# A change to a kernel

A Trainium2 kernel in Tile. Each change is traced through the code before it is run; then its result is given, and at the end why.

## The reference

~~~python
import jax, jax.numpy as jnp
from jax import lax
import numpy as np
D_MODEL = 1024
BATCH = 1
SEQ = 256
DEPTH = 2
CHUNK = 64
D_POOL = D_MODEL // 4
POOL_WINDOWS = (2, 4, 8, 16)
N_POOL_GROUPS = len(POOL_WINDOWS)
POOL_GROUP = D_POOL // N_POOL_GROUPS
D_GMLP = 3 * D_MODEL // 8
GMLP_HEADS = 4
GMLP_HEAD_DIM = D_GMLP // GMLP_HEADS
GMLP_BLOCK = 128
D_CONV = D_MODEL - D_POOL - D_GMLP
CONV_WIDTH = 31
D_MIX = D_POOL + D_GMLP + D_CONV
D_IN = D_POOL + 2 * D_GMLP + 2 * D_CONV
D_FF = 2816
N_EXPERTS = 8
TOP_K = 2
D_FF_EXPERT = 3584
N_DENSE = (DEPTH + 1) // 2
N_MOE = DEPTH // 2
EPS = 1e-6
kernel_name = "hybrid_pool_gmlp_conv_moe_trunk"
def rms_norm(x, g):
    xf = x.astype(jnp.float32)
    y = xf * lax.rsqrt(jnp.mean(xf * xf, axis=-1, keepdims=True) + EPS)
    return (y * g.astype(jnp.float32)).astype(x.dtype)
def layer_norm(x, g, b):
    xf = x.astype(jnp.float32)
    mu = jnp.mean(xf, axis=-1, keepdims=True)
    var = jnp.mean(jnp.square(xf - mu), axis=-1, keepdims=True)
    y = (xf - mu) * lax.rsqrt(var + EPS)
    return (y * g.astype(jnp.float32) + b.astype(jnp.float32)).astype(x.dtype)
def pool_mixer(a, w, scale):
    B, S, _ = a.shape
    af = a.astype(jnp.float32)
    csum = jnp.cumsum(af, axis=1)
    t = jnp.arange(1, S + 1, dtype=jnp.float32)
    outs = []
    for gi, win in enumerate(POOL_WINDOWS):
        sl = slice(gi * POOL_GROUP, (gi + 1) * POOL_GROUP)
        c = csum[..., sl]
        c_prev = jnp.pad(c[:, :-win], ((0, 0), (win, 0), (0, 0)))
        mean = (c - c_prev) / jnp.minimum(t, float(win))[None, :, None]
        outs.append(mean - af[..., sl])
    y = jnp.stack(outs, axis=2).astype(a.dtype)
    y = jnp.einsum('bsgc,gcd->bsgd', y, w).reshape(B, S, D_POOL)
    return y * scale
def gmlp_mixer(u, v, g, ws, b):
    B, S, _ = u.shape
    v = rms_norm(v, g)
    n_blk = S // GMLP_BLOCK
    vb = v.reshape(B, n_blk, GMLP_BLOCK, GMLP_HEADS, GMLP_HEAD_DIM)
    ci = jnp.arange(GMLP_BLOCK) // CHUNK
    mask = ci[:, None] >= ci[None, :]
    ws_m = jnp.where(mask[None], ws, jnp.zeros_like(ws))
    z = jnp.einsum('hij,bnjhc->bnihc', ws_m, vb) + b.T[None, None, :, :, None]
    return u * z.reshape(B, S, D_GMLP)
def conv_module(val, gate, w_dw, b_dw, ln_g, ln_b, w_pw, b_pw):
    h = val * jax.nn.sigmoid(gate)
    h = lax.conv_general_dilated(
        h, w_dw[:, None, :], window_strides=(1,),
        padding=((CONV_WIDTH - 1, 0),),
        dimension_numbers=('NWC', 'WIO', 'NWC'),
        feature_group_count=D_CONV) + b_dw
    h = jax.nn.silu(layer_norm(h, ln_g, ln_b))
    return h @ w_pw + b_pw
def swiglu(h, wg, wu, wd):
    return (jax.nn.silu(h @ wg) * (h @ wu)) @ wd
def moe_swiglu(h, router, wg, wu, wd):
    B, S, D = h.shape
    t = h.reshape(B * S, D)
    logits = t.astype(jnp.float32) @ router.astype(jnp.float32)
    top_v, top_i = lax.top_k(logits, TOP_K)
    top_w = jax.nn.softmax(top_v, axis=-1)
    gates = jnp.sum(jax.nn.one_hot(top_i, N_EXPERTS, dtype=jnp.float32)
                    * top_w[..., None], axis=1)
    out = jnp.zeros_like(t)
    for e in range(N_EXPERTS):
        out = out + gates[:, e:e + 1].astype(t.dtype) * swiglu(t, wg[e], wu[e], wd[e])
    return out.reshape(B, S, D)
def setup_inputs(seed: int = 0) -> dict:
    key = jax.random.key(seed)
    k = jax.random.split(key, 26)
    f32 = jnp.float32
    nrm = lambda kk, shape, s: jax.random.normal(kk, shape, f32) * s
    return {
        "x": nrm(k[0], (BATCH, SEQ, D_MODEL), 1.0),
        "norm1_g": 1.0 + nrm(k[1], (DEPTH, D_MODEL), 0.05),
        "w_in": nrm(k[2], (DEPTH, D_MODEL, D_IN), D_MODEL ** -0.5),
        "pool_w": nrm(k[3], (DEPTH, N_POOL_GROUPS, POOL_GROUP, POOL_GROUP), POOL_GROUP ** -0.5),
        "pool_scale": 1.0 + nrm(k[4], (DEPTH, D_POOL), 0.1),
        "gm_norm_g": 1.0 + nrm(k[5], (DEPTH, D_GMLP), 0.05),
        "gm_ws": nrm(k[6], (DEPTH, GMLP_HEADS, GMLP_BLOCK, GMLP_BLOCK), 0.5 * GMLP_BLOCK ** -0.5),
        "gm_b": 1.0 + nrm(k[7], (DEPTH, GMLP_HEADS, GMLP_BLOCK), 0.1),
        "conv_dw_w": nrm(k[8], (DEPTH, CONV_WIDTH, D_CONV), CONV_WIDTH ** -0.5),
        "conv_dw_b": nrm(k[9], (DEPTH, D_CONV), 0.02),
        "conv_ln_g": 1.0 + nrm(k[10], (DEPTH, D_CONV), 0.05),
        "conv_ln_b": nrm(k[11], (DEPTH, D_CONV), 0.02),
        "conv_pw_w": nrm(k[12], (DEPTH, D_CONV, D_CONV), D_CONV ** -0.5),
        "conv_pw_b": nrm(k[13], (DEPTH, D_CONV), 0.02),
        "w_out": nrm(k[14], (DEPTH, D_MIX, D_MODEL), D_MIX ** -0.5),
        "norm2_g": 1.0 + nrm(k[15], (DEPTH, D_MODEL), 0.05),
        "ffn_wg": nrm(k[16], (N_DENSE, D_MODEL, D_FF), D_MODEL ** -0.5),
        "ffn_wu": nrm(k[17], (N_DENSE, D_MODEL, D_FF), D_MODEL ** -0.5),
        "ffn_wd": nrm(k[18], (N_DENSE, D_FF, D_MODEL), D_FF ** -0.5),
        "moe_router": nrm(k[19], (N_MOE, D_MODEL, N_EXPERTS), D_MODEL ** -0.5),
        "moe_wg": nrm(k[20], (N_MOE, N_EXPERTS, D_MODEL, D_FF_EXPERT), D_MODEL ** -0.5),
        "moe_wu": nrm(k[21], (N_MOE, N_EXPERTS, D_MODEL, D_FF_EXPERT), D_MODEL ** -0.5),
        "moe_wd": nrm(k[22], (N_MOE, N_EXPERTS, D_FF_EXPERT, D_MODEL), D_FF_EXPERT ** -0.5),
        "final_g": 1.0 + nrm(k[23], (D_MODEL,), 0.05),
    }
def reference(x, norm1_g, w_in, pool_w, pool_scale, gm_norm_g, gm_ws, gm_b,
              conv_dw_w, conv_dw_b, conv_ln_g, conv_ln_b, conv_pw_w, conv_pw_b,
              w_out, norm2_g, ffn_wg, ffn_wu, ffn_wd,
              moe_router, moe_wg, moe_wu, moe_wd, final_g):
    splits = [D_POOL, D_POOL + D_GMLP, D_POOL + 2 * D_GMLP,
              D_POOL + 2 * D_GMLP + D_CONV]
    for l in range(DEPTH):
        h = rms_norm(x, norm1_g[l])
        p = h @ w_in[l]
        a, u, v, cv, cg = jnp.split(p, splits, axis=-1)
        ya = pool_mixer(a, pool_w[l], pool_scale[l])
        yb = gmlp_mixer(u, v, gm_norm_g[l], gm_ws[l], gm_b[l])
        yc = conv_module(cv, cg, conv_dw_w[l], conv_dw_b[l], conv_ln_g[l],
                         conv_ln_b[l], conv_pw_w[l], conv_pw_b[l])
        x = x + jnp.concatenate([ya, yb, yc], axis=-1) @ w_out[l]
        h = rms_norm(x, norm2_g[l])
        if l % 2 == 0:
            j = l // 2
            x = x + swiglu(h, ffn_wg[j], ffn_wu[j], ffn_wd[j])
        else:
            j = l // 2
            x = x + moe_swiglu(h, moe_router[j], moe_wg[j], moe_wu[j], moe_wd[j])
    return rms_norm(x, final_g)
_drawn_inputs = setup_inputs
def setup_inputs(seed=0):
    import zlib
    import numpy as np
    out = dict(_drawn_inputs(seed))
    spreads = {}
    factors = {}
    for name, (base, spread) in spreads.items():
        noise = np.random.default_rng([zlib.crc32(name.encode()), seed]).standard_normal(out[name].shape)
        drawn = base * np.exp(spread * noise) if base else spread * noise
        out[name] = __import__('jax').numpy.asarray(drawn.astype(out[name].dtype))
    for name, factor in factors.items():
        out[name] = (out[name] * factor).astype(out[name].dtype)
    return out
~~~

## The kernel

This version passes the check below. Parts that the changes do not touch are left out, as marked.

~~~python
from collections import deque
from contextlib import ExitStack
import numpy as np
import concourse.bass as bass
import concourse.tile as tile
from concourse import mybir
from concourse._compat import with_exitstack
F32 = mybir.dt.float32
F32R = mybir.dt.float32r
I32 = mybir.dt.int32
AF = mybir.ActivationFunctionType
ALU = mybir.AluOpType
AX = mybir.AxisListType
P = 128
D = 1024
S = 256
NT = 2
DEPTH = 2
KD = D // P
DC = 384
NCT = DC // P
HEADS = 4
HD = DC // HEADS
CW = 31
DPOOL = 256
DFF = 2816
NFC = DFF // 256
E = 8
DFE = 3584
NEC = DFE // 512
EPS = 1e-6
QW = 1024
WINDOWS = (2, 4, 8, 16)
HALO = 16
GROUPS = (("c0", 256), ("c1", 256), ("c2", 256), ("a", DPOOL), ("v", DC), ("u", DC))
LOOKAHEAD = 4
RAW = 2048
NRAW = 14
HALF = 64
QUARTER = 32
CAP = HALF + QUARTER
POOLED = 'vvvppppppvppvvvvppvvpp'
ZQ = 3
NSIDE = 12
FILL = [(11, 0), (4, 0), (1, 0), (21, 0), (0, 0), (0, 0), (18, 7), (0, 13), (0, 3), (11, 13), (1, 0), (0, 0), (0, 0), (0, 0), (3, 0), (6, 0), (99, 99)]
PC_DW = 0
PC_DWB = PC_DW + NCT * CW
PC_LNG = PC_DWB + NCT
PC_LNB = PC_LNG + NCT
PC_PWB = PC_LNB + NCT
PC_PS = PC_PWB + NCT
PC_GMB = PC_PS + 2
PC_N = PC_GMB + HEADS
CC_ID = 0
CC_TRI = CC_ID + P
CC_IOTA = CC_TRI + P
CC_LT = CC_IOTA + P
CC_N = CC_LT + E * E
CM_F = 0
CM_H = CM_F + 4 * P
CM_P = CM_H + 4 * HALO
CM_N = CM_P + 4 * HALO
class Stream:
    def __init__(self, load, split, chunks, slots):
        self.load, self.split = load, split
        self.pieces, self.units = [], []
        for ap, sizes, *more in chunks:
            whole = bool(more and more[0])
            per = more[1] if len(more) > 1 else max(1, RAW // max(sizes))
            at = 0
            for j in range(0, len(sizes), per):
                group = sizes[j:j + per]
                off = 0
                for n in group:
                    self.units.append((len(self.pieces), off, n, off + n == sum(group), whole))
                    off += n
                b, at0 = (ap, at) if len(ap.shape) == 2 else (ap[at // RAW], at % RAW)
                self.pieces.append(b[:, at0:at0 + off])
                at += off
        self.tiles, self.parts, self.slots = {}, {}, deque(slots)
        self.loaded = self.cut = self.used = self.freed = 0
    def mark(self):
        return dict(self.tiles), dict(self.parts), deque(self.slots), self.loaded, self.cut, self.used, self.freed
    def back(self, mark):
        tiles, parts, slots, self.loaded, self.cut, self.used, self.freed = mark
        self.tiles, self.parts, self.slots = dict(tiles), dict(parts), deque(slots)
    def loads(self, upto=None):
        while self.slots and self.loaded < min(len(self.pieces) if upto is None else upto, len(self.pieces)):
            self.tiles[self.loaded] = self.slots.popleft()
            self.load(self.tiles[self.loaded], self.pieces[self.loaded])
            self.loaded += 1
    def release(self, i):
        self.slots.append(self.tiles.pop(i))
        self.loads()
    def pump(self, ahead=LOOKAHEAD, pool=False):
        while self.cut < min(self.freed + ahead, len(self.units)):
            i, off, n, last, whole = self.units[self.cut]
            src = self.tiles[i][:, off:off + n]
            self.parts[self.cut] = src if whole else self.split(src, n, pool)
            self.cut += 1
            if last and not whole:
                self.release(i)
    def get(self):
        self.used += 1
        return self.parts.pop(self.used - 1)
    def done(self, pool=False):
        i, _, _, last, whole = self.units[self.freed]
        self.freed += 1
        if last and whole:
            self.release(i)
        self.pump(pool=pool)
@with_exitstack
def trunk_kernel(ctx, tc, x_in, w_in, w_out, ffn_gu, ffn_d, moe_g, moe_u, moe_d, router,
                 params, gains, gm_gain, gm_wsT, pool_w, conv_pw, consts, pool_m, out):
    nc = tc.nc
    PS = bass.MemoryType.PSUM
    con = ctx.enter_context(tc.tile_pool(name="con", bufs=1))
    raw = ctx.enter_context(tc.tile_pool(name="raw", bufs=1))
    spl = ctx.enter_context(tc.tile_pool(name="spl", bufs=LOOKAHEAD))
    acc = ctx.enter_context(tc.tile_pool(name="acc", bufs=4, space=PS))
    gup = ctx.enter_context(tc.tile_pool(name="gup", bufs=2, space=PS))
    tpp = ctx.enter_context(tc.tile_pool(name="tpp", bufs=2, space=PS))
    wk = ctx.enter_context(tc.tile_pool(name="wk", bufs=2))
    hp = ctx.enter_context(tc.tile_pool(name="hp", bufs=1))
    ctx.enter_context(tc.manual_schedule())
    V, A, G, T = nc.vector, nc.scalar, nc.gpsimd, nc.tensor
    ring = [raw.tile([P, RAW], F32, name="wraw%d" % i) for i in range(NRAW)]
    def load(w, src):
        nc.sync.dma_start(out=w[:, :src.shape[1]], in_=src)
    def split(src, n, pool):
        hi = spl.tile([P, QW], F32R, tag="whi", name="whi")
        lo = spl.tile([P, QW], F32R, tag="wlo", name="wlo")
        A.activation(hi[:, :n], src, AF.Copy)
        (G if pool else V).tensor_tensor(out=lo[:, :n], in0=src, in1=hi[:, :n], op=ALU.subtract)
        return hi, lo
# ... lines 136 to 138 left out
        for _, width in GROUPS:
# ... lines 140 to 151 left out
    def expert_chunks(opening):
        ch = []
        last = E * NEC
        for i in range(last + 1):
            per = 1 if i >= last - 1 else 2
            if i < last:
                ch += [(w[i // NEC, i % NEC], [QW] * 4, bool(i) or w is moe_u or not opening, per)
                       for w in (moe_g, moe_u)]
            if i:
                ch.append((moe_d[(i - 1) // NEC, (i - 1) % NEC], [QW] * 3 + [512] * 2 if i == last else [QW] * 4,
                           True, per))
        return ch
    W = Stream(load, split, chunks + expert_chunks(True), ring)
    cst = con.tile([P, CC_N], F32, name="cst")
    A.dma_start(out=cst[:], in_=consts)
    ident = cst[:, CC_ID:CC_ID + P]
    tri = cst[:, CC_TRI:CC_TRI + P]
    iota1 = cst[:, CC_IOTA:CC_IOTA + P]
    x = con.tile([P, NT, D], F32, name="x")
    def load_x(t):
        for hf in range(2):
            nc.sync.dma_start(out=x[:, t, hf * 512:(hf + 1) * 512],
                              in_=x_in[t * P:(t + 1) * P, hf * 512:(hf + 1) * 512])
    par = con.tile([P, DEPTH, PC_N], F32, name="par")
    mh = con.tile([P, 1], F32, name="mh")
    V.memset(mh[:], -0.5)
    one = con.tile([P, 1], F32, name="one")
    V.memset(one[:], 1.0)
    ones = one[:].broadcast_to([P, P])
    rt = con.tile([P, KD, E], F32, name="rt")
    sel = con.tile([P, NT, E], F32, name="sel")
    gate = con.tile([P, NT, E], F32, name="gate")
    pos = con.tile([P, NT, E], F32, name="pos")
    def split_x(ps, hi, lo):
        A.activation(hi, ps, AF.Copy)
        V.tensor_tensor(out=lo, in0=ps, in1=hi, op=ALU.subtract)
    def mm3(ps, xh, xl, wh, wl, start, stop):
        T.matmul(ps, xh, wh, start=start, stop=False)
        T.matmul(ps, xh, wl, start=False, stop=False)
        T.matmul(ps, xl, wh, start=False, stop=stop)
    def mm_unit(ps, xh, xl, w, k0, n, width, last=KD, started=False):
        for kk in range(n):
            sl = slice(kk * width, (kk + 1) * width)
            k = k0 + kk
            mm3(ps, xh[:, k, :], xl[:, k, :], w[0][:, sl], w[1][:, sl],
                k == 0 and not started, k == last - 1)
    def rsqrt(dst, src, scalar1, op0):
        V.tensor_scalar(out=dst, in0=src, scalar1=scalar1, scalar2=EPS, op0=op0, op1=ALU.add)
        G.tensor_tensor(out=dst, in0=dst, in1=mh[:], op=ALU.pow)
    def gain(i):
        g = wk.tile([P, D], F32, tag="gain", name="gain", bufs=2)
        nc.sync.dma_start(out=g[:], in_=gains[i:i + 1, :].broadcast_to([P, D]))
        return g
    def transposes(src, n):
        ps = tpp.tile([P, 4, P], F32, tag="tp", name="tps")
        for j in range(n):
            T.transpose(ps[:, j, :], src[:, j * P:(j + 1) * P], ident)
        return ps
    def rms_start(t, hold=None):
        hs = hold[0][t] if hold else [wk.tile([P, 512], F32, tag="h", name="h", bufs=3) for _ in range(2)]
        return hs, wk.tile([P, 2], F32, tag="ss", name="ss"), hold and hold[1]
    def rms_half(t, hf, state, add=None):
        hs, ss, g = state
        sl = slice(hf * 512, (hf + 1) * 512)
        xs = x[:, t, sl]
        if add is not None:
            V.tensor_tensor(out=xs, in0=add[:], in1=xs, op=ALU.add)
        if g:
            V.tensor_tensor(out=hs[hf][:], in0=xs, in1=g[:, sl], op=ALU.mult)
        A.activation(add[:] if g else hs[hf][:], xs, AF.Square, scale=1.0 / 32.0, accum_out=ss[:, hf:hf + 1])
    def rms_root(state):
        ss = state[1]
        rsqrt(ss[:, 0:1], ss[:, 0:1], ss[:, 1:2], ALU.add)
    def rms_end(t, g, state):
        hs, ss, left = state
        if left:
            return hs, ss
        for hf in range(2):
            sl = slice(hf * 512, (hf + 1) * 512)
            V.scalar_tensor_tensor(out=hs[hf][:], in0=x[:, t, sl], scalar=ss[:, 0:1], in1=g[:, sl],
                                   op0=ALU.mult, op1=ALU.mult)
        return hs
    def rms(t, g, add=None, hold=None):
        state = rms_start(t, hold)
        for hf in range(2):
            rms_half(t, hf, state, add and add[hf])
        rms_root(state)
        return rms_end(t, g, state)
    def across(name, t, shape=(KD, P), dtype=F32R):
        return hp.tile([P, *shape], dtype, tag="%s%d" % (name, t), name=name)
    def flipper():
        hh, hl = [None] * NT, [None] * NT
        def put(t, hs):
            hh[t], hl[t] = across("hh", t), across("hl", t)
            for q in range(2):
                ps = transposes(hs[q], 4)
                split_x(ps[:], hh[t][:, 4 * q:4 * q + 4, :], hl[t][:, 4 * q:4 * q + 4, :])
        return hh, hl, put
    def small_loads(l, mx, stage):
        if stage == 0:
            if l == 0:
                nc.sync.dma_start(out=par[:], in_=params)
            mx.gm_g = mx.pool.tile([P, DC], F32, name="gm_g")
            nc.sync.dma_start(out=mx.gm_g[:], in_=gm_gain[l:l + 1, :].broadcast_to([P, DC]))
            mx.wsT = mx.pool.tile([P, HEADS, P], F32, name="wsT")
            nc.sync.dma_start(out=mx.wsT[:], in_=gm_wsT[l])
        else:
            mx.cm = mx.pool.tile([P, CM_N], F32, name="cm")
            nc.sync.dma_start(out=mx.cm[:], in_=pool_m)
            mx.pbd = mx.pool.tile([P, 2, P], F32, name="pbd")
# ... lines 262 to 267 left out
    def mixing(l, mx, hh, hl, second):
        pool = mx.pool
        tmp = lambda name: wk.tile([P, 512], F32, tag="h", name=name, bufs=3)
        small = lambda name: pool.tile([P, S], F32, tag="th", name=name, bufs=3)
        cb = pool.tile([P, NCT, CW - 1 + S], F32, name="cb")
        mix_f = pool.tile([P, NT, 4, P], F32, name="mixf")
        banks = [gup.tile([P, 2, S], F32, tag="gu", name="ps_conv") for _ in range(2)]
        sums = [banks[c % 2][:, c // 2, :] for c in range(NCT)]
        part = pool.tile([P, S], F32, name="part")
        waiting, side = [], []
        plan = iter(FILL)
        def fill():
            n, m = next(plan)
            for f in side[:m]:
                f()
            del side[:m]
            while n and any(q for _, q in waiting):
                c, q = max(((c, q) for c, q in waiting if q), key=lambda w: (w[0] % 2 != fill.last, len(w[1])))
                fill.last = c % 2
                q.pop(0)()
                n -= 1
        fill.last = None
        turn = [0]
        def done():
            W.done(pool=POOLED[min(turn[0], len(POOLED) - 1)] == "p")
            turn[0] += 1
        def tap(c, k, n):
# ... lines 295 to 297 left out
            if k < n:
                if k == 0:
                    A.activation(part[:], i, AF.Identity, scale=wcol, bias=bias)
                else:
                    pt = pool.tile([P, S], F32, tag="pt", name="pt", bufs=3)
# ... lines 303 to 311 left out
        def conv(c, n=0):
            rest = [lambda k=k: tap(c, k, n) for k in range(n, CW)]
            side.extend(lambda k=k: tap(c, k, n) for k in range(n))
            if n:
                side.append(lambda: waiting.append((c, rest)))
            else:
                waiting.append((c, rest))
        def glu_a(ps):
            pv = ps[:].rearrange("p (t n) -> p t n", t=NT)
            th = small("th")
            tv = th[:].rearrange("p (t n) -> p t n", t=NT)
            A.activation(tv, pv[:, :, P:], AF.Tanh, scale=0.5)
            V.scalar_tensor_tensor(out=tv, in0=tv, scalar=1.0, in1=pv[:, :, :P], op0=ALU.add, op1=ALU.mult)
            return th
        def glu_b(c, th):
            ps = transposes(th, NT)
            A.activation(cb[:, c, CW - 1:], ps[:, :NT, :].rearrange("p t n -> p (t n)"), AF.Copy, scale=0.5)
        def narrow(ps, t):
            return ps[:, t * 256:(t + 1) * 256]
        G.memset(cb[:, :, :CW - 1], 0.0)
        pc = [acc.tile([P, 512], F32, tag="acc", name="ps_c") for _ in range(2)]
        us = [W.get() for _ in range(4)]
# ... lines 334 to 344 left out
        mx.pw = wk.tile([P, NCT, DC], F32, tag="gain", name="pw", bufs=2)
        nc.sync.dma_start(out=mx.pw[:], in_=conv_pw[l])
        ps = acc.tile([P, 512], F32, tag="acc", name="ps_c")
        us = [W.get() for _ in range(2)]
# ... lines 349 to 360 left out
        pa = acc.tile([P, 512], F32, tag="acc", name="ps_a")
        us = [W.get() for _ in range(2)]
# ... lines 363 to 373 left out
        pv = [acc.tile([P, 512], F32, tag="acc", name="ps_v") for _ in range(NT)]
# ... lines 375 to 389 left out
        for t in range(NT):
            v = tmp("vn")[:, :DC]
            ss = pool.tile([P, 1], F32, tag="ssv", name="ssv", bufs=2)
# ... lines 393 to 396 left out
        pu = [acc.tile([P, 512], F32, tag="acc", name="ps_u") for _ in range(NT)]
        pz = [None] * NT
        for q in range(4):
# ... lines 400 to 410 left out
            if q == ZQ:
                for t in range(NT):
                    pz[t] = acc.tile([P, 512], F32, tag="acc", name="ps_z")
# ... lines 414 to 425 left out
        po = [[acc.tile([P, 512], F32, tag="acc", name="ps_o") for _ in range(2)] for _ in range(NT)]
        def out_unit(q, hf):
            u = W.get()
            for t in range(NT):
                for kk in range(2):
                    T.matmul(po[t][hf][:], mix_f[:, t, 2 * q + kk, :], u[:, kk * 512:(kk + 1) * 512],
                             start=(q == 0 and kk == 0), stop=False)
            done()
# ... lines 434 to 451 left out
        us = [W.get() for _ in range(4)]
        def products(t, i):
            mm_unit(po[t][i // 2][:], mix[t][:, 0], mix[t][:, 1], us[i], 2 * (i % 2), 2, 512, started=True, last=4)
        return products, po
    def conv_a(t, cb):
        ps = tpp.tile([P, 4, P], F32, tag="tp", name="ps_ct")
        for c in range(NCT):
            T.transpose(ps[:, c, :], cb[:, c, CW - 1 + t * P:CW - 1 + (t + 1) * P], ident)
        return ps
    def conv_b(ps, mx, tmp):
        st = mx.pool.tile([P, 6], F32, tag="st", name="st", bufs=2)
        mv = mx.pool.tile([P, 2], F32, tag="mv", name="mv", bufs=2)
        pf = ps[:, :NCT, :].rearrange("p c s -> p (c s)")
        V.bn_stats(st[:], pf)
        V.bn_aggr(mv[:], st[:])
        V.tensor_scalar(out=mv[:, 1:2], in0=mv[:, 1:2], scalar1=EPS, scalar2=None, op0=ALU.add)
        G.tensor_tensor(out=mv[:, 1:2], in0=mv[:, 1:2], in1=mh[:], op=ALU.pow)
        xn = tmp("xn")[:, :DC]
        V.tensor_scalar(out=xn, in0=pf, scalar1=mv[:, 0:1], scalar2=mv[:, 1:2],
                        op0=ALU.subtract, op1=ALU.mult)
        return xn
    def conv_c(l, xn, tmp):
        ps = transposes(xn, NCT)
        sT = tmp("sT")[:, :DC]
        for c in range(NCT):
            A.activation(sT[:, c * P:(c + 1) * P], ps[:, c, :], AF.Silu,
                         scale=par[:, l, PC_LNG + c:PC_LNG + c + 1], bias=par[:, l, PC_LNB + c:PC_LNB + c + 1])
        return sT
    def conv_d(l, t, sT, pw, mix):
        ps = tpp.tile([P, 4, P], F32, tag="tp", name="pps")
        for d in range(NCT):
            for c in range(NCT):
                T.matmul(ps[:, d, :], pw[:, c, d * P:(d + 1) * P], sT[:, c * P:(c + 1) * P],
                         start=(c == 0), stop=(c == NCT - 1))
        for d in range(NCT):
            b = par[:, l, PC_PWB + d:PC_PWB + d + 1]
            A.activation(mix[:, 0, 1 + d, :], ps[:, d, :], AF.Identity, bias=b)
            V.scalar_tensor_tensor(out=mix[:, 1, 1 + d, :], in0=ps[:, d, :], scalar=b,
                                   in1=mix[:, 0, 1 + d, :], op0=ALU.add, op1=ALU.subtract)
    def pool_a(t, aS, cm, small):
        ps = tpp.tile([P, 512], F32, tag="tp", name="ps_m")
# ... lines 493 to 506 left out
    def pool_b(l, t, dT, pbd, mix_f):
        ps = tpp.tile([P, 512], F32, tag="tp", name="ps_b")
        for c in range(2):
            T.matmul(ps[:, c * P:(c + 1) * P], pbd[:, c, :], dT[:, c * P:(c + 1) * P], start=True, stop=True)
        for c in range(2):
            sc = par[:, l, PC_PS + c:PC_PS + c + 1]
            A.activation(mix_f[:, t, c, :], ps[:, c * P:(c + 1) * P], AF.Copy, scale=sc)
    def ffn(ff, hh, hl, second, g_next):
        y = []
        def swish(gu):
            s = ff.tile([P, 256], F32, tag="silu", name="silu", bufs=4)
            A.activation(s[:], gu[:, :256], AF.Silu)
            V.tensor_tensor(out=s[:], in0=s[:], in1=gu[:, 256:], op=ALU.mult)
            return s
        def flip_act(s):
            ah = ff.tile([P, 2, P], F32R, tag="ah", name="ah", bufs=4)
            al = ff.tile([P, 2, P], F32R, tag="al", name="al", bufs=4)
            ps = transposes(s, 2)
            split_x(ps[:, :2, :], ah[:], al[:])
            return ah, al
        def down(c, t, j, a, u):
            for hf in range(2):
                sl = slice(hf * 512, (hf + 1) * 512)
                mm3(y[t][hf][:], a[0][:, j, :], a[1][:, j, :], u[0][:, sl], u[1][:, sl],
                    c == 0 and j == 0, c == NFC - 1 and j == 1)
        act = None
        for c in range(NFC):
            if c:
                gu = [gup.tile([P, 512], F32, tag="gu", name="ps_gu") for _ in range(NT)]
            else:
                gu = [acc.tile([P, 512], F32, tag="acc", name="ps_gu0") for _ in range(NT)]
            held = c in (0, NFC - 1)
            us = []
            for q in range(4):
                us.append(W.get())
                for t in range(1 if held else NT):
                    if c == 0 and q == 3:
                        second()
                    mm_unit(gu[t][:], hh[t], hl[t], us[q], 2 * q, 2, 512)
                if not held:
                    W.done()
                if c == 1 and q == 1:
                    act = [flip_act(s[t]) for t in range(NT)]
            if held:
                s0 = swish(gu[0])
                for q in range(4):
                    mm_unit(gu[1][:], hh[1], hl[1], us[q], 2 * q, 2, 512)
                    W.done()
                s = [s0, swish(gu[1])]
            else:
                s = [swish(gu[t]) for t in range(NT)]
            if c == 0:
                y += [[acc.tile([P, 512], F32, tag="acc", name="ffn_y") for _ in range(2)] for _ in range(NT)]
            if c == NFC - 1:
                break
            if act:
                for j in range(2):
                    u = W.get()
                    for t in range(NT):
                        down(c - 1, t, j, act[t], u)
                    W.done()
            if c:
                act = [flip_act(s[t]) for t in range(NT)]
        last = [flip_act(s[0])]
        us = [W.get() for _ in range(4)]
        def products(t, i):
            if i == 2 and t == 0:
                last.append(flip_act(s[1]))
            down(NFC - 2 + i // 2, t, i % 2, (act if i < 2 else last)[t], us[i])
        return products, y
    def boundary(products, ps, g, put, early, hold=None):
# ... lines 578 to 581 left out
        for i in range(4):
# ... lines 583 to 585 left out
            if i < 2:
                W.done(pool=i == 1)
            if early and i == 2:
                state = rms_start(1, hold)
                rms_half(1, 0, state, ps[1][0])
        if not early:
            state = rms_start(1, hold)
            rms_half(1, 0, state, ps[1][0])
        rms_half(1, 1, state, ps[1][1])
        rms_root(state)
        W.done()
        hs1 = rms_end(1, g, state)
        W.done()
        return hs0, hs1
    lt = cst[:, CC_LT:CC_LT + E * E].rearrange("p (a b) -> p a b", a=E)
    def logits(t, hh, hl, rts):
        ps = acc.tile([P, 512], F32, tag="acc", name="ps_r")
        for k in range(KD):
            T.matmul(ps[:, :2 * E], hh[t][:, k, :], rts[:, k, :], start=(k == 0), stop=False)
            T.matmul(ps[:, :2 * E], hl[t][:, k, :], rts[:, k, :], start=False, stop=(k == KD - 1))
        return ps
    def choose(t, ps, ss, mo):
        L = mo.tile([P, E], F32, tag="L", name="L", bufs=2)
        A.activation(L[:], ps[:, E:2 * E], AF.Copy)
        V.tensor_tensor(out=L[:], in0=ps[:, :E], in1=L[:], op=ALU.add)
        V.tensor_scalar(out=L[:], in0=L[:], scalar1=ss, scalar2=None, op0=ALU.mult)
        La = L[:].unsqueeze(2).broadcast_to([P, E, E])
        Lb = L[:].unsqueeze(1).broadcast_to([P, E, E])
        gt = mo.tile([P, E, E], F32, tag="gt", name="gt")
        eq = mo.tile([P, E, E], F32, tag="eq", name="eq")
# ... lines 616 to 619 left out
        rank = mo.tile([P, E], F32, tag="rank", name="rank", bufs=2)
# ... lines 621 to 623 left out
    def places(t):
        ps = acc.tile([P, 512], F32, tag="acc", name="ps_p")
        T.matmul(ps[:, :E], tri, sel[:, t, :], start=True, stop=(t == 0))
        if t:
            T.matmul(ps[:, :E], ones, sel[:, 0, :], start=False, stop=True)
        V.scalar_tensor_tensor(out=pos[:, t, :], in0=ps[:, :E], scalar=1.0, in1=sel[:, t, :],
                               op0=ALU.add, op1=ALU.mult)
    def weigh_a(t, L, sv, vs):
        V.tensor_tensor(out=sv[:], in0=sel[:, t, :], in1=L[:], op=ALU.mult)
        V.tensor_reduce(out=vs[:], in_=sv[:], axis=AX.X, op=ALU.add)
        V.tensor_scalar(out=vs[:], in0=vs[:], scalar1=-0.5, scalar2=None, op0=ALU.mult)
    def weigh_b(t, L, sv, vs):
        A.activation(sv[:], L[:], AF.Tanh, bias=vs[:])
    def weigh_c(t, sv):
        V.tensor_scalar(out=sv[:], in0=sv[:], scalar1=0.5, scalar2=0.5, op0=ALU.mult, op1=ALU.add)
        V.tensor_tensor(out=gate[:, t, :], in0=sv[:], in1=sel[:, t, :], op=ALU.mult)
    def count(mo):
        ps = acc.tile([P, 512], F32, tag="acc", name="ps_n")
        for t in range(NT):
            T.matmul(ps[:, :E], ones, sel[:, t, :], start=(t == 0), stop=(t == NT - 1))
        many = mo.tile([P, E], I32, name="many")
        V.tensor_scalar(out=many[:], in0=ps[:, :E], scalar1=HALF + 0.5, scalar2=None, op0=ALU.is_gt)
        most = mo.tile([P, 1], F32, name="most")
        V.tensor_reduce(out=most[:], in_=ps[:, :E], axis=AX.X, op=ALU.max)
        mosti = mo.tile([P, 1], I32, name="mosti")
        V.tensor_copy(mosti[:], most[:])
        return many, mosti
    class Room:
        def __init__(self, mo):
            self.Sg = [mo.tile([P, NT, P], F32, name="Sg%d" % i) for i in range(2)]
            self.ST = [mo.tile([P, NT, P], F32R, name="ST%d" % i) for i in range(2)]
            self.s = mo.tile([P, 3, P], F32, name="silu2")
            self.ah = [mo.tile([P, 3, P], F32, name="eah%d" % i) for i in range(2)]
            self.yl = mo.tile([P, 512], F32R, name="yl")
            self.ys = None
        def take(self):
            if self.ys is None:
# ... lines 661 to 666 left out
                self.tp = [tpp.tile([P, 4, P], F32, tag="tp", name="ps_tp") for _ in range(2)]
                self.gu = [gup.tile([P, 512], F32, tag="gu", name="ps_gu") for _ in range(2)]
                self.gx, self.ux, self.y, self.yx = (acc.tile([P, 512], F32, tag="acc", name=name)
                                                     for name in ("ps_gx", "ps_ux", "ps_y", "ps_yx"))
                for b in (self.gx, self.ux, self.yx):
                    V.memset(b[:, :256], 0.0)
    def experts(room, tok, W, gf, weighing=(), opening=None, counts=None):
        weighing = list(weighing)
        index = {}
        def reach(e):
            if counts:
                index[e] = T.value_load(counts[0][0:1, e:e + 1])
        def extra(e, do):
            if counts:
                with tc.If(index[e] > 0):
                    do()
            else:
                do()
        def gather(e):
            Sg, ST = room.Sg[e % 2], room.ST[e % 2]
            for t in range(NT):
                V.tensor_scalar(out=Sg[:, t, :], in0=iota1, scalar1=pos[:, t, e:e + 1],
                                scalar2=None, op0=ALU.is_equal)
            yield
            xs = room.xs[e % 2]
            for q in range(2):
                ps = room.tp[q]
                for kk in range(4):
                    k = 4 * q + kk
                    for t in range(NT):
                        T.matmul(ps[:, kk, :], tok[:, t, k * P:(k + 1) * P], Sg[:, t, :],
                                 start=(t == 0), stop=(t == NT - 1))
                A.activation(xs[:, 4 * q:4 * q + 2, :], ps[:, :2, :], AF.Copy)
                V.tensor_copy(xs[:, 4 * q + 2:4 * q + 4, :], ps[:, 2:, :])
                yield
            ps = room.tp[0]
            for t in range(NT):
                T.transpose(ps[:, t, :], Sg[:, t, :], ident)
            A.activation(ST[:], ps[:, :NT, :], AF.Copy)
            reach(e)
            yield
        def wide(ps, at, left, right, start, stop):
            for r in range(2):
                T.matmul(ps[HALF * r:HALF * (r + 1), at:at + 256], left, right[:, 256 * r:256 * (r + 1)],
                         start=start, stop=stop, skip_group_check=True)
        def slim(ps, at, left, right, start, stop):
            for r in range(4):
                T.matmul(ps[QUARTER * r:QUARTER * (r + 1), at:at + P], left, right[:, P * r:P * (r + 1)],
                         start=start, stop=stop, skip_group_check=True)
        def up(e, us, ps, form, at):
            xs = room.xs[e % 2]
            for k in range(KD):
                form(ps, 0, xs[:, k, at], us[k // 2][:, k % 2 * 512:(k % 2 + 1) * 512], k == 0, k == KD - 1)
        FIRST, LAST = slice(0, HALF), slice(HALF, HALF + QUARTER)
        def silu(c):
            s = room.s
            A.activation(s[:, :2, :].rearrange("p a b -> p (a b)"), room.gu[0][:, :256], AF.Silu)
            A.activation(s[:, 2, :], room.gx[:, :P], AF.Silu)
        def times():
            s = room.s
            s0 = s[:, :2, :].rearrange("p a b -> p (a b)")
            V.tensor_tensor(out=s0, in0=s0, in1=room.gu[1][:, :256], op=ALU.mult)
            V.tensor_tensor(out=s[:, 2, :], in0=s[:, 2, :], in1=room.ux[:, :P], op=ALU.mult)
        def turn(ah):
            tp = room.tp[1]
            for j in range(3):
                T.transpose(tp[:, j, :], room.s[:, j, :], ident)
            A.activation(ah[:, :1, :], tp[:, :1, :], AF.Copy)
            V.tensor_copy(ah[:, 1:, :], tp[:, 1:3, :])
        def down_first(c, ah, j, hf, w, stop):
            wide(room.y, 256 * hf, ah[:, j % 2, HALF * (j // 2):HALF * (j // 2 + 1)], w,
                 c + j + hf == 0, stop)
        def down_last(c, ah, j, hf, w, stop):
            slim(room.yx, P * hf, ah[:, 2, QUARTER * j:QUARTER * (j + 1)], w, c + j + hf == 0, stop)
        def down(e, c, ah, us):
            for part in range(2):
                def do():
                    for j in range(4):
                        for hf in range(2):
                            (down_last if part else down_first)(c, ah, j, hf, us[j][:, hf * 512:(hf + 1) * 512],
                                                                c == NEC - 1 and j == 3)
                extra(e, do) if part else do()
        def cut_y(hf):
            ys = room.ys[hf]
            for slots, n, m, ps, at in ((FIRST, HALF, 256, room.y, 256 * hf), (LAST, QUARTER, P, room.yx, P * hf)):
                for r in range(P // n):
                    o, i = ys[slots, m * r:m * (r + 1)], ps[n * r:n * (r + 1), at:at + m]
                    if r % 2:
                        A.activation(o, i, AF.Copy)
                    else:
                        V.tensor_copy(o, i)
            yh = wk.tile([P, 512], F32R, tag="h", name="yh", bufs=3)
            yl = room.yl if hf else wk.tile([P, 512], F32R, tag="h", name="yl", bufs=3)
            split_x(ys, yh[:], yl[:])
            return yh, yl
        def combine(e, hf, yh, yl, after=None):
            for t in range(NT):
                ps = room.tp[t]
                pf = ps[:].rearrange("p a b -> p (a b)")
                T.matmul(pf, room.ST[e % 2][:, t, :], yh[:], start=True, stop=False)
                T.matmul(pf, room.ST[e % 2][:, t, :], yl[:], start=False, stop=True)
                xs = x[:, t, hf * 512:(hf + 1) * 512]
                V.scalar_tensor_tensor(out=xs, in0=pf, scalar=gate[:, t, e:e + 1], in1=xs,
                                       op0=ALU.mult, op1=ALU.add)
                if after:
                    after(t, hf, ps)
        coming = gather(0)
        opened = opening(coming) if opening else None
        room.take()
        list(coming)
        pend, late = None, 0
        for e in range(E):
            coming = gather(e + 1) if e + 1 < E else iter(())
            for c in range(NEC):
                for i in range(2):
                    if opened and e + c + i == 0:
                        for t in range(NT):
                            wide(room.gu[0], 0, room.Sg[0][:, t, FIRST], opened[t], t == 0, t == NT - 1)
                        for t in range(NT):
                            slim(room.gx, 0, room.Sg[0][:, t, LAST], opened[t], t == 0, t == NT - 1)
                        A.activation(room.s[:, :2, :].rearrange("p a b -> p (a b)"), room.gu[0][:, :256], AF.Copy)
                        A.activation(room.s[:, 2, :], room.gx[:, :P], AF.Copy)
                        continue
                    us = [W.get() for _ in range(4)]
                    up(e, us, room.gu[i], wide, FIRST)
                    extra(e, lambda: up(e, us, (room.gx, room.ux)[i], slim, LAST))
                    for _ in range(4):
                        W.done()
                    if i == 0:
                        if c == 1 and e + c == 1:
                            turn(room.ah[0])
                        silu(c)
                        if c == 1 and e:
                            for hf in range(2):
                                combine(e - 1, hf, *late[hf])
                times()
                if pend:
                    us = [W.get() for _ in range(4)]
                    down(*pend, us)
                    for _ in range(4):
                        W.done()
                    if pend[1] == NEC - 1:
                        late = [cut_y(hf) for hf in range(2)]
                    turn(room.ah[c % 2])
                if c > 1:
                    next(coming, None)
                if e == 0 and 1 < c < 2 + len(weighing):
                    weighing[c - 2]()
                pend = (e, c, room.ah[c % 2])
        e, c, ah = pend
        W.pump(5)
        us = [W.get() for _ in range(3)]
        for part, form in enumerate((down_first, down_last)):
            def do():
                for j in range(3):
                    for hf in range(2):
                        form(c, ah, j, hf, us[j][:, hf * 512:(hf + 1) * 512], False)
            extra(e, do) if part else do()
        late = []
        for hf in range(2):
            u = W.get()
            down_first(c, ah, 3, hf, u, True)
            extra(e, lambda: down_last(c, ah, 3, hf, u, True))
            late.append(cut_y(hf))
        for _ in range(5):
            W.done()
        states = [(room.hx[2 * t:2 * t + 2], wk.tile([P, 2], F32, tag="ss", name="ss"), None) for t in range(NT)]
        for hf in range(2):
            combine(e, hf, *late[hf], lambda t, hf, ps: rms_half(t, hf, states[t]))
        for t in range(NT):
            rms_root(states[t])
# ... lines 838 to 844 left out
    mix_ctx = tc.tile_pool(name="mx0", bufs=1)
# ... lines 846 to 853 left out
    hs0 = rms(0, g)
    W.pump(1, pool=True)
    put(0, hs0)
    W.pump(2)
    state = rms_start(1)
    for hf in range(2):
        rms_half(1, hf, state)
    rms_root(state)
    W.pump(3)
    hs1 = rms_end(1, g, state)
    W.pump()
    gf = gain(DEPTH)
    products, ps = mixing(0, mx, hh, hl, lambda: put(1, hs1))
    hh, hl, put = flipper()
    hs0, hs1 = boundary(products, ps, gf, put, True)
    mix_ctx.__exit__(None, None, None)
    with tc.tile_pool(name="ff", bufs=2) as ff:
        g = gain(1)
        products, ps = ffn(ff, hh, hl, lambda: put(1, hs1), g)
        nc.sync.dma_start(out=rt[:], in_=router)
        hh, hl, put = flipper()
        hs0, hs1 = boundary(products, ps, g, put, False)
    mix_ctx = tc.tile_pool(name="mx1", bufs=1)
# ... lines 877 to 880 left out
    gf = gain(DEPTH + 1)
    products, ps = mixing(1, mx, hh, hl, lambda: put(1, hs1))
    mix_ctx.__exit__(None, None, None)
    mo = ctx.enter_context(tc.tile_pool(name="mo", bufs=1))
    tok = mo.tile([P, NT, D], F32, name="tok")
    hold = [[tok[:, t, hf * 512:(hf + 1) * 512] for hf in range(2)] for t in range(NT)], gf
    rts = mo.tile([P, KD, 2 * E], F32R, name="rts")
    split_x(rt[:], rts[:, :, :E], rts[:, :, E:])
    Ls, counts = [None] * NT, []
    hh, hl, put = flipper()
    (hs0, ss0), (hs1, ss1) = boundary(products, ps, gf, lambda t, hs: put(t, hs[0]), True, hold=hold)
    gf = gain(2 * DEPTH)
    def opening(coming):
        hs, ss = (hs0, hs1), (ss0[:, 0:1], ss1[:, 0:1])
        def route(t):
            Ls[t] = choose(t, logits(t, hh, hl, rts), ss[t], mo)
        def scale(t):
            for h in hs[t]:
                A.activation(h[:], h[:], AF.Copy, scale=ss[t])
        def counted():
            counts.extend(count(mo))
            next(coming)
        between = {(0, 0): (put, 1, hs1), (0, 1): (scale, 0), (0, 2): (route, 0), (0, 3): (route, 1),
                   (1, 0): (scale, 1), (1, 1): (places, 0), (1, 2): (places, 1), (1, 3): (counted,)}
        us = [W.get() for _ in range(4)]
        s = []
        for t in range(NT):
            ps = gup.tile([P, 512], F32, tag="gu", name="ps_gu0")
            for q in range(4):
                mm_unit(ps[:], hh[t], hl[t], us[q], 2 * q, 2, 512)
                if (t, q) in between:
                    f, *args = between[t, q]
                    f(*args)
                if t:
                    W.done(pool=q in (1, 2))
            s.append(wk.tile([P, 512], F32, tag="h", name="s", bufs=3))
            A.activation(s[t][:], ps[:], AF.Silu, scale=ss[t])
        return s
    def weighing():
        sv = [(mo.tile([P, E], F32, name="sv%d" % t), mo.tile([P, 1], F32, name="vs%d" % t)) for t in range(NT)]
        return [lambda: [weigh_a(t, Ls[t], *sv[t]) for t in range(NT)],
                lambda: [weigh_b(t, Ls[t], *sv[t]) for t in range(NT)],
                lambda: [weigh_c(t, sv[t][0]) for t in range(NT)]]
    room = Room(mo)
    experts(room, tok, W, gf, weighing(), opening, counts)
    over = nc.values_load(counts[1][0:1, 0:1], min_val=0, max_val=S)
# ... lines 927 to 933 left out
def _kxn(w, kt):
    k, n = w.shape
    return w.reshape(kt, P, n).transpose(1, 0, 2)
def _blocks(w):
    *outer, p, n = w.shape
    return np.moveaxis(w.reshape(*outer, p, n // RAW, RAW), -2, -3)
def _consts():
    c = np.zeros((P, CC_N), np.float32)
    i = np.arange(P)
    c[:, CC_ID:CC_ID + P] = np.eye(P)
    c[:, CC_TRI:CC_TRI + P] = i[:, None] < i[None, :]
    c[:, CC_IOTA:CC_IOTA + P] = i[None, :] + 1
    a = np.arange(E)
    c[:, CC_LT:CC_LT + E * E] = (a[None, :] < a[:, None]).reshape(-1)
    return c
def _pool_matrices():
    c = np.zeros((P, CM_N), np.float32)
    i = np.arange(P)
    d = i[None, :] - i[:, None]
    for g, w in enumerate(WINDOWS):
        inside = (d >= 0) & (d < w)
        c[:, CM_F + g * P:CM_F + (g + 1) * P] = inside / np.float32(w) - (d == 0)
        c[:, CM_H + g * HALO:CM_H + (g + 1) * HALO] = (
            inside / np.minimum(i[None, :] + 1, w).astype(np.float32) - (d == 0))[:, :HALO]
        dp = d[:, :HALO] + P
        c[:, CM_P + g * HALO:CM_P + (g + 1) * HALO] = ((dp >= 0) & (dp < w)) / np.float32(w)
    return c
# ... lines 961 to 999 left out
def kernel(**inputs):
# ... lines 1001 to 1004 left out
    for name, a in _layout(inputs).items():
        arrays[f"in_{name}_dram"] = a
        args.append(nc.dram_tensor(f"in_{name}_dram", a.shape, mybir.dt.from_np(a.dtype), kind="ExternalInput").ap())
    args.append(nc.dram_tensor("out_0_dram", (S, D), F32, kind="ExternalOutput").ap())
# ... lines 1009 to 1013 left out
~~~

## The check

Each version is built for the chip and then run in the instruction-level simulator with its race detector on. The run must end, and the outputs must be finite and agree with the reference within bounds. A version can fail by a data race, a semaphore race, a deadlock, NaN or inf, wrong values, a read of memory that it has not written, or a refusal by the build. The simulator fills memory that was never written with NaN and refuses most reads of bytes that still belong to an earlier tile. Tile gives a tile its slot at its first write; tiles of one tag take their slots in the order in which the code first writes them, while other ready work may be reordered; a deadlock over slots is found when the kernel is built. The race detector takes semaphore waits and drains, with what follows from them, as order. Queue order serves between TensorE's matmuls and transposes, except in the row-tile case below; on another engine it does not order a compute instruction's write after an earlier compute instruction's read, whatever the distance. It also counts as data races, when nothing orders them, two engines on one PSUM bank and 32-partition quadrant, reads included; two matmuls from different row tiles of one tiling mode into one bank and quadrant; and two Pool instructions in which different Q7 cores both read or both write the same 16 partitions, the cores being counted from each operand's start partition. A wait on an engine's compute instruction covers its earlier compute instructions. Most reads of SBUF or PSUM bytes last written under another tensor's name are refused, padding included.

## Change 1, to the kernel above

~~~diff
--- before.py
+++ after.py
@@ -652,7 +652,7 @@
         def __init__(self, mo):
             self.Sg = [mo.tile([P, NT, P], F32, name="Sg%d" % i) for i in range(2)]
             self.ST = [mo.tile([P, NT, P], F32R, name="ST%d" % i) for i in range(2)]
-            self.s = mo.tile([P, 3, P], F32, name="silu2")
+            self.s = [mo.tile([P, 3, P], F32, name="silu%d" % i) for i in range(2)]
             self.ah = [mo.tile([P, 3, P], F32, name="eah%d" % i) for i in range(2)]
             self.yl = mo.tile([P, 512], F32R, name="yl")
             self.ys = None
@@ -718,19 +718,19 @@
             for k in range(KD):
                 form(ps, 0, xs[:, k, at], us[k // 2][:, k % 2 * 512:(k % 2 + 1) * 512], k == 0, k == KD - 1)
         FIRST, LAST = slice(0, HALF), slice(HALF, HALF + QUARTER)
-        def silu(c):
-            s = room.s
+        def silu(s):
             A.activation(s[:, :2, :].rearrange("p a b -> p (a b)"), room.gu[0][:, :256], AF.Silu)
-            A.activation(s[:, 2, :], room.gx[:, :P], AF.Silu)
-        def times():
-            s = room.s
+        def times(s):
             s0 = s[:, :2, :].rearrange("p a b -> p (a b)")
             V.tensor_tensor(out=s0, in0=s0, in1=room.gu[1][:, :256], op=ALU.mult)
+        def both(s, have):
+            if not have:
+                A.activation(s[:, 2, :], room.gx[:, :P], AF.Silu)
             V.tensor_tensor(out=s[:, 2, :], in0=s[:, 2, :], in1=room.ux[:, :P], op=ALU.mult)
-        def turn(ah):
+        def turn(s, ah):
             tp = room.tp[1]
             for j in range(3):
-                T.transpose(tp[:, j, :], room.s[:, j, :], ident)
+                T.transpose(tp[:, j, :], s[:, j, :], ident)
             A.activation(ah[:, :1, :], tp[:, :1, :], AF.Copy)
             V.tensor_copy(ah[:, 1:, :], tp[:, 1:3, :])
         def down_first(c, ah, j, hf, w, stop):
@@ -738,14 +738,10 @@
                  c + j + hf == 0, stop)
         def down_last(c, ah, j, hf, w, stop):
             slim(room.yx, P * hf, ah[:, 2, QUARTER * j:QUARTER * (j + 1)], w, c + j + hf == 0, stop)
-        def down(e, c, ah, us):
-            for part in range(2):
-                def do():
-                    for j in range(4):
-                        for hf in range(2):
-                            (down_last if part else down_first)(c, ah, j, hf, us[j][:, hf * 512:(hf + 1) * 512],
-                                                                c == NEC - 1 and j == 3)
-                extra(e, do) if part else do()
+        def down(c, ah, us, form):
+            for j in range(4):
+                for hf in range(2):
+                    form(c, ah, j, hf, us[j][:, hf * 512:(hf + 1) * 512], c == NEC - 1 and j == 3)
         def cut_y(hf):
             ys = room.ys[hf]
             for slots, n, m, ps, at in ((FIRST, HALF, 256, room.y, 256 * hf), (LAST, QUARTER, P, room.yx, P * hf)):
@@ -778,42 +774,55 @@
         for e in range(E):
             coming = gather(e + 1) if e + 1 < E else iter(())
             for c in range(NEC):
+                sc = room.s[c % 2]
+                have = opened and e + c == 0
+                gus, slims = [], []
+                W.pump(12)
                 for i in range(2):
-                    if opened and e + c + i == 0:
+                    if have and i == 0:
                         for t in range(NT):
                             wide(room.gu[0], 0, room.Sg[0][:, t, FIRST], opened[t], t == 0, t == NT - 1)
                         for t in range(NT):
                             slim(room.gx, 0, room.Sg[0][:, t, LAST], opened[t], t == 0, t == NT - 1)
-                        A.activation(room.s[:, :2, :].rearrange("p a b -> p (a b)"), room.gu[0][:, :256], AF.Copy)
-                        A.activation(room.s[:, 2, :], room.gx[:, :P], AF.Copy)
+                        A.activation(sc[:, :2, :].rearrange("p a b -> p (a b)"), room.gu[0][:, :256], AF.Copy)
+                        A.activation(sc[:, 2, :], room.gx[:, :P], AF.Copy)
                         continue
                     us = [W.get() for _ in range(4)]
+                    gus.append(us)
                     up(e, us, room.gu[i], wide, FIRST)
-                    extra(e, lambda: up(e, us, (room.gx, room.ux)[i], slim, LAST))
-                    for _ in range(4):
-                        W.done()
+                    slims.append(lambda us=us, i=i: up(e, us, (room.gx, room.ux)[i], slim, LAST))
                     if i == 0:
-                        if c == 1 and e + c == 1:
-                            turn(room.ah[0])
-                        silu(c)
+                        silu(sc)
+                        if pend:
+                            turn(*pend[2:])
                         if c == 1 and e:
                             for hf in range(2):
                                 combine(e - 1, hf, *late[hf])
-                times()
+                times(sc)
+                held = 4 * len(gus)
                 if pend:
                     us = [W.get() for _ in range(4)]
-                    down(*pend, us)
-                    for _ in range(4):
-                        W.done()
-                    if pend[1] == NEC - 1:
-                        late = [cut_y(hf) for hf in range(2)]
-                    turn(room.ah[c % 2])
+                    pe, pc, _, ah = pend
+                    down(pc, ah, us, down_first)
+                    fall = lambda: down(pc, ah, us, down_last)
+                    if pe == e:
+                        slims.append(fall)
+                    else:
+                        extra(pe, fall)
+                    held += 4
+                extra(e, lambda: [f() for f in slims])
+                both(sc, have)
+                for _ in range(held):
+                    W.done()
+                if pend and pend[1] == NEC - 1:
+                    late = [cut_y(hf) for hf in range(2)]
                 if c > 1:
                     next(coming, None)
                 if e == 0 and 1 < c < 2 + len(weighing):
                     weighing[c - 2]()
-                pend = (e, c, room.ah[c % 2])
-        e, c, ah = pend
+                pend = (e, c, sc, room.ah[c % 2])
+        e, c, sc, ah = pend
+        turn(sc, ah)
         W.pump(5)
         us = [W.get() for _ in range(3)]
         for part, form in enumerate((down_first, down_last)):
~~~

### Trace

1. The diff, hunk by hunk.
 - `Room.__init__`: the single tile `silu2` becomes two tiles `silu0` and `silu1`, each [P, 3, P] F32, in pool `mo`.
 - `silu(s)` takes its tile and handles only `gu[0]`. `times(s)` handles only the first two rows with `gu[1]`. The new `both(s, have)` does row 2 from `gx` and `ux`. `turn(s, ah)` reads the given tile and uses `tp[1]`.
 - `down` loses its own `extra` and takes a `form`.
 - Main loop: `W.pump(12)` is added, slim matmuls are collected into one `extra`, all `W.done()` calls move to the end of the trip, and `turn` of the pending chunk moves into the next trip. `pend` becomes a 4-tuple.
 - Tail: `turn(sc, ah)` comes before `W.pump(5)`.

2. Space. Is there room for 1536 more bytes per partition?
 - Raw ring: 14 × 8192 = 114688. `spl`: 4 × 2 × 4096 = 32768. Sum 147456.
 - `con`: 1792 + 8192 + about 896 + 32 + 32 + 256 + 192 = 11392. Sum 158848.
 - `wk`: 9216 + 6144 + 64 = 15424. `hp`: 4 × 4096 = 16384. Sum 190656.
 - `mo` as printed: about 9568 for `tok`, `rts` and the routing tiles, then 2048 + 2048 + 3072 (new) + 3072 + 2048 = 12288. Total 212512.
 - The Trainium skill's SBUF page gives about 208 KiB usable, which is 212992. A few hundred bytes remain. `choose` and `take` are partly left out, so the sum is not complete, but no printed line exceeds the limit.

3. Weight stream. Can `get()` miss a part when twelve units are held?
 - Stream order per block i is gate(i), up(i), down(i-1), four units each. The gets follow that order.
 - First trip (e=0, c=0): the gate units were used in `opening`. `W.pump(12)` cuts up(0), gate(1), up(1). One get of 4 follows, `held` = 4, four `done` calls.
 - Trip e=0, c=1: `freed` is at gate(1). `pump(12)` cuts gate(1), up(1), down(0). Twelve gets, `held` = 8 + 4 = 12, twelve `done` calls.
 - Last trip (e=7, c=6): `per` is 1, so twelve units are twelve pieces in 14 slots. `self.tiles` has them, since every released slot is reloaded at once. The tail has five units and five `done` calls.
 - All these units have `whole` true, so `pump` adds no instructions and no `spl` slots. The load into a freed slot is emitted after the slim matmuls that read it. No stall and no early overwrite follows.

4. Closures. Does a lambda see the wrong `us`?
 - `lambda us=us, i=i` binds both. `fall` reads `pc`, `ah`, `us`, and it runs in the same trip before any of these is rebound. `e` and `pe` agree when `fall` joins `slims`. At an expert change it gets its own `extra(pe, fall)` with `index[e-1]`, which `reach` filled earlier.

5. Row 2 when the branch is not taken. `both` reads `gx` and `ux` outside the `If`.
 - `take` sets their first 256 columns to 0.0 and later contents are finite products. Each gather gives those slots zero weight in `ST`. When the branch is taken, both matmul groups precede `both`. For `have`, row 2 was copied from `gx` before, and `ux` is filled by the i=1 lambda. That holds.

6. PSUM. `gx`, `ux`, `y`, `yx`, `gu[0]`, `gu[1]`, `tp[0]`, `tp[1]` are separate bank-sized tiles. Start flags still fall on the first matmul of each group in each quadrant: `c + j + hf == 0` for `y` and `yx`, `k == 0` for `up`. All operands contract over 128 partitions, so there are no differing row tiles. Grouping the slim matmuls in one `If` keeps the order within each bank. The expert-change case has `cut_y` for e-1 after down(e-1, 6) and before down(e, 0) in the next trip, so `y` and `yx` are read before they restart.

7. The two `silu` tiles and the delayed `turn`. Is the pending chunk's tile still intact when `turn` transposes it?
 - The choice is `sc = room.s[c % 2]`. Within a trip the order is `silu(sc)`, then `if pend: turn(*pend[2:])`.
 - e=0, c=0: `sc` = s[0], no `pend`. After `times` and `both`, `pend` = (0, 0, s[0], ah[0]).
 - e=0, c=1: `silu` writes s[1] and `turn` reads s[0]. Distinct tiles.
 - e=0, c=6: `silu` writes s[0], `turn` reads s[1] from c=5. Distinct. `pend` = (0, 6, s[0], ah[0]).
 - e=1, c=0: NEC = 3584 // 512 = 7, so chunk indices run 0 to 6 and the parity does not alternate across experts. `sc` = s[0] again. `silu(s[0])` writes rows 0 and 1 from `gu[0]`, now silu(gate) of expert 1, chunk 0. Then `turn(s[0], ah[0])` transposes rows 0 and 1 of that tile.
 - Rows 0 and 1 hold silu(gate)·up of expert 0, chunk 6 up to that `silu`; nothing between saves them. Row 2 is still right, because `both` runs later.

8. What follows from it. Tile orders the accesses as the code writes them: the `turn` transpose sees the later ScalarE write as its producer, so no race arises. The bytes are finite and written under the same tile name.
 - `down(6, ah[0], us, down_first)` then multiplies expert 0's last down weights by silu(gate) values of expert 1, on expert 1's tokens, without the up factor.
 - `wide(room.y, ...)` adds this into `y` for the first 64 slots, `cut_y` takes it, and `combine(0, ...)` adds it to `x`.
 - Would the neighbouring `ah` be harmed too? ah[0] from c=6 is read by its down matmuls in the same trip and rewritten at c=1, in order. Only `s` is hit.
 - The same happens at every change e-1 → e for e = 1 to 7, so seven experts lose one chunk of seven, 512 of 3584 hidden columns, and get foreign values instead. The tail's `turn(sc, ah)` for e=7 has no `silu` before it and is right.

9. Size of the error. Each token has two experts, and every token uses at least one of experts 0 to 6. A seventh of the hidden sum is replaced by unrelated values of order one. This is far above rounding noise. The overflow path chosen from `counts[1]` is left out; it would only apply for more tokens than the slots hold, and it does not touch this error in the ordinary case.

10. Weighing. Stream depth, closures, banks and start flags close; the printed space total is tight but under the limit. The reuse of `room.s[0]` across each expert change is certain on every schedule, since it lies in the emitted order. The run should end with finite outputs that disagree with the reference.

Verdict before the run: it gives wrong values (chance of passing: 3 in 100).

### Result

The version gave wrong values.

~~~text
output 0 (1, 256, 1024): relative error 1.222e-01 (under 2e-2 is asked for); farthest at (0, 56, 812): -1.7410427331924438 for -2.4300951957702637
~~~

## Trying a fix

Step 7 of the trace found this fault; the relative error 1.222e-01 at output 0 fits its lost chunk. `sc = room.s[c % 2]` set it off: the tile must alternate over all chunks, across experts too. `room.ah[c % 2]` may stay, being filled and used within one trip.

~~~diff
--- before.py
+++ after.py
@@ -775,5 +775,5 @@
             coming = gather(e + 1) if e + 1 < E else iter(())
             for c in range(NEC):
-                sc = room.s[c % 2]
+                sc = room.s[(e * NEC + c) % 2]
                 have = opened and e + c == 0
                 gus, slims = [], []
~~~

With NEC = 7, chunk 6 of expert 0 takes index 6 and chunk 0 of expert 1 index 7, so `silu(sc)` and the pending `turn` use different tiles at all seven changes. `pend` carries the tile itself, so the tail still turns the right one. No tile, semaphore or stream count is added, and the first trip keeps `room.s[0]`. The remaining risk is a second wrong value that the first hid, which the trace's other steps make unlikely. Chance of passing: 95 in 100.

The patched version passed the check.

The run passes: with the index taken over all chunks, no further fault shows in the check (the patched version was not run on a chip). The patch cures the fault. The pending chunk now lies in a tile that the next `silu` does not write, so the delayed `turn` and the collected slim matmuls are kept and no order is added. Nothing of the change is given up, and the printed lines show no other place to mend.

## Why change 1 failed

The deciding rule comes from the code: the live tile must not be the one written next. Before the change there was one `silu2` tile, but each `turn` was emitted before the next `silu`, which protected the product. The conflicting accesses to the reused tile are ordered as emitted, so a chip executing the failing program would compute the same wrong chunk (not run).

The trace in hindsight. The forecast was right. Step 7 decided it by carrying the parity over the expert change, and step 8 followed the bytes on from there; both hold. The space total in step 2 was made with `take` partly left out; the runs produced outputs, so space was no obstacle. The pass of the patched version also settles the doubts about a stall in the weight stream, a data race and NaN from row 2. Step 9 set aside the overflow path, whose code is left out.

To carry over. When a change delays a read past the next write and relies on two alternating tiles, run the index across the outer loop's boundary: an inner index modulo 2 repeats there if the inner trip count is odd.
